# A change to a kernel

A Trainium2 kernel in Tile for eight cores. Each change is traced through the code before it is run; then its result is given, and at the end why.

## The reference

~~~python
import math
import jax, jax.numpy as jnp
from jax import lax
import numpy as np
D_MODEL = 1024
BATCH = 1
SEQ = 512
DEPTH = 2
N_MIXERS = 2
N_HEADS = 16
A_LATENT = 128
A_VHEAD = 64
IDX_HEADS = 8
IDX_DIM = 64
TOPK_MAX = 256
Q_BLOCK = 128
B_KV_HEADS = 2
B_HEAD_DIM = 64
WINDOW = 128
D_FF = ((8 * D_MODEL + 3 * 256 - 1) // (3 * 256)) * 256
REL_BUCKETS = 32
REL_MAX_DIST = 128
EPS = 1e-6
A_SIZES = [N_HEADS * A_LATENT, A_LATENT, IDX_HEADS * IDX_DIM, IDX_DIM, IDX_HEADS]
A_IN = sum(A_SIZES)
B_SIZES = [N_HEADS * B_HEAD_DIM, B_KV_HEADS * B_HEAD_DIM, B_KV_HEADS * B_HEAD_DIM]
B_IN = sum(B_SIZES)
N_A_LAYERS = (DEPTH + 1) // 2
N_B_LAYERS = DEPTH // 2
kernel_name = "hybrid_dsa_swa_sink_t5bias_swiglu"
def _split(proj, sizes):
    offs, o = [], 0
    for s in sizes[:-1]:
        o += s
        offs.append(o)
    return jnp.split(proj, offs, axis=-1)
def rms_norm(x, g):
    xf = x.astype(jnp.float32)
    y = xf * lax.rsqrt(jnp.mean(xf * xf, axis=-1, keepdims=True) + EPS)
    return (y * g.astype(jnp.float32)).astype(x.dtype)
def rel_bucket(rel):
    n = jnp.maximum(rel, 0)
    max_exact = REL_BUCKETS // 2
    nf = jnp.maximum(n, max_exact).astype(jnp.float32)
    large = max_exact + (jnp.log(nf / max_exact) / math.log(REL_MAX_DIST / max_exact)
                         * (REL_BUCKETS - max_exact)).astype(jnp.int32)
    large = jnp.minimum(large, REL_BUCKETS - 1)
    return jnp.where(n < max_exact, n, large)
def dsa_mixer(h, w_in, latent_g, w_uv, w_out, rel_bias):
    B, T, _ = h.shape
    H, R = N_HEADS, A_LATENT
    k_sel = min(TOPK_MAX, T // 4)
    nblk = T // Q_BLOCK
    q_lat, c_kv, q_idx, k_idx, w_idx = _split(h @ w_in, A_SIZES)
    q_lat = q_lat.reshape(B, T, H, R)
    q_idx = q_idx.reshape(B, T, IDX_HEADS, IDX_DIM)
    c_kv = rms_norm(c_kv, latent_g)
    w_idx = w_idx * (IDX_HEADS ** -0.5)
    def to_blocks(a):
        return jnp.moveaxis(a.reshape((B, nblk, Q_BLOCK) + a.shape[2:]), 1, 0)
    s_pos = jnp.arange(T)
    def block(args):
        i, qlb, qib, wib = args
        t_pos = i * Q_BLOCK + jnp.arange(Q_BLOCK)
        dots = jnp.einsum('bqjd,bsd->bqjs', qib, k_idx) * (IDX_DIM ** -0.5)
        score = jnp.einsum('bqj,bqjs->bqs', wib, jax.nn.relu(dots)).astype(jnp.float32)
        causal = s_pos[None, :] <= t_pos[:, None]
        score = jnp.where(causal[None], score, -jnp.inf)
        _, idx = lax.top_k(score, k_sel)
        valid = idx <= t_pos[None, :, None]
        kv = jax.vmap(lambda c, ix: c[ix])(c_kv, idx)
        logits = jnp.einsum('bqhr,bqkr->bhqk', qlb, kv).astype(jnp.float32) * (R ** -0.5)
        bias = rel_bias[rel_bucket(t_pos[None, :, None] - idx)]
        logits = logits + jnp.transpose(bias, (0, 3, 1, 2)).astype(jnp.float32)
        logits = jnp.where(valid[:, None], logits, -jnp.inf)
        p = jax.nn.softmax(logits, axis=-1).astype(kv.dtype)
        return jnp.einsum('bhqk,bqkr->bqhr', p, kv)
    o = lax.map(block, (jnp.arange(nblk), to_blocks(q_lat), to_blocks(q_idx), to_blocks(w_idx)))
    o = jnp.moveaxis(o, 0, 1).reshape(B, T, H, R)
    o = jnp.einsum('bthr,hrd->bthd', o, w_uv).reshape(B, T, H * A_VHEAD)
    return o @ w_out
def swa_mixer(h, w_in, b_in, sinks, w_out, b_out, rel_bias):
    B, T, _ = h.shape
    W, G, KV, Dh = WINDOW, N_HEADS // B_KV_HEADS, B_KV_HEADS, B_HEAD_DIM
    nb = T // W
    q, k, v = _split(h @ w_in + b_in, B_SIZES)
    q = q.reshape(B, nb, W, KV, G, Dh)
    k = k.reshape(B, nb, W, KV, Dh)
    v = v.reshape(B, nb, W, KV, Dh)
    def with_prev(a):
        prev = jnp.pad(a, ((0, 0), (1, 0), (0, 0), (0, 0), (0, 0)))[:, :-1]
        return jnp.concatenate([prev, a], axis=2)
    kk, vv = with_prev(k), with_prev(v)
    logits = jnp.einsum('bnqkgd,bnskd->bnkgqs', q, kk).astype(jnp.float32) * (Dh ** -0.5)
    rel = (W + jnp.arange(W))[:, None] - jnp.arange(2 * W)[None, :]
    in_win = (rel >= 0) & (rel < W)
    key_exists = (jnp.arange(nb)[:, None] * W + jnp.arange(2 * W)[None, :] - W) >= 0
    mask = in_win[None] & key_exists[:, None, :]
    bias = rel_bias[rel_bucket(rel)].reshape(W, 2 * W, KV, G)
    logits = logits + jnp.transpose(bias, (2, 3, 0, 1)).astype(jnp.float32)
    logits = jnp.where(mask[None, :, None, None], logits, -jnp.inf)
    sink = jnp.broadcast_to(sinks.reshape(KV, G)[None, None, :, :, None, None].astype(jnp.float32),
                            logits.shape[:-1] + (1,))
    p = jax.nn.softmax(jnp.concatenate([logits, sink], axis=-1), axis=-1)[..., :-1]
    o = jnp.einsum('bnkgqs,bnskd->bnqkgd', p.astype(vv.dtype), vv)
    return o.reshape(B, T, N_HEADS * Dh) @ w_out + b_out
def swiglu(h, w_gate_up, w_down):
    g, u = jnp.split(h @ w_gate_up, 2, axis=-1)
    return (jax.nn.silu(g) * u) @ w_down
def setup_float32(seed: int = 0) -> dict:
    key = jax.random.key(0)
    ks = jax.random.split(key, 20)
    f = jnp.float32
    def w(k, shape, fan_in):
        return jax.random.normal(k, shape, f) * (fan_in ** -0.5)
    def gain(k, shape):
        return 1.0 + 0.02 * jax.random.normal(k, shape, f)
    return {
        "x": jax.random.normal(ks[0], (BATCH, SEQ, D_MODEL), f),
        "rel_bias": 0.5 * jax.random.normal(ks[1], (REL_BUCKETS, N_HEADS), f),
        "attn_norm": gain(ks[2], (DEPTH, D_MODEL)),
        "ffn_norm": gain(ks[3], (DEPTH, D_MODEL)),
        "final_norm": gain(ks[4], (D_MODEL,)),
        "a_w_in": w(ks[5], (N_A_LAYERS, D_MODEL, A_IN), D_MODEL),
        "a_latent_norm": gain(ks[6], (N_A_LAYERS, A_LATENT)),
        "a_w_uv": w(ks[7], (N_A_LAYERS, N_HEADS, A_LATENT, A_VHEAD), A_LATENT),
        "a_w_out": w(ks[8], (N_A_LAYERS, N_HEADS * A_VHEAD, D_MODEL), N_HEADS * A_VHEAD),
        "b_w_in": w(ks[9], (N_B_LAYERS, D_MODEL, B_IN), D_MODEL),
        "b_b_in": 0.02 * jax.random.normal(ks[10], (N_B_LAYERS, B_IN), f),
        "b_sinks": 0.5 * jax.random.normal(ks[11], (N_B_LAYERS, N_HEADS), f),
        "b_w_out": w(ks[12], (N_B_LAYERS, N_HEADS * B_HEAD_DIM, D_MODEL), N_HEADS * B_HEAD_DIM),
        "b_b_out": 0.02 * jax.random.normal(ks[13], (N_B_LAYERS, D_MODEL), f),
        "ffn_w_gate_up": w(ks[14], (DEPTH, D_MODEL, 2 * D_FF), D_MODEL),
        "ffn_w_down": w(ks[15], (DEPTH, D_FF, D_MODEL), D_FF),
    }
def reference_float32(x, rel_bias, attn_norm, ffn_norm, final_norm,
              a_w_in, a_latent_norm, a_w_uv, a_w_out,
              b_w_in, b_b_in, b_sinks, b_w_out, b_b_out,
              ffn_w_gate_up, ffn_w_down):
    for layer in range(DEPTH):
        j = layer // N_MIXERS
        h = rms_norm(x, attn_norm[layer])
        if layer % N_MIXERS == 0:
            x = x + dsa_mixer(h, a_w_in[j], a_latent_norm[j], a_w_uv[j], a_w_out[j], rel_bias)
        else:
            x = x + swa_mixer(h, b_w_in[j], b_b_in[j], b_sinks[j], b_w_out[j], b_b_out[j], rel_bias)
        h = rms_norm(x, ffn_norm[layer])
        x = x + swiglu(h, ffn_w_gate_up[layer], ffn_w_down[layer])
    return rms_norm(x, final_norm)
_drawn_inputs = setup_float32
def setup_float32(seed=0):
    import zlib
    import numpy as np
    out = dict(_drawn_inputs(seed))
    spreads = {}
    factors = {'ffn_norm': 2.842,
     'final_norm': 8.289,
     'a_latent_norm': 6.796,
     'b_b_in': 21.914,
     'b_sinks': 31.51,
     'b_b_out': 18.451}
    for name, (base, spread) in spreads.items():
        noise = np.random.default_rng([zlib.crc32(name.encode()), seed]).standard_normal(out[name].shape)
        drawn = base * np.exp(spread * noise) if base else spread * noise
        out[name] = __import__('jax').numpy.asarray(drawn.astype(out[name].dtype))
    for name, factor in factors.items():
        out[name] = (out[name] * factor).astype(out[name].dtype)
    return out
def setup_inputs():
    return {k: jnp.asarray(v).astype(jnp.bfloat16) for k, v in setup_float32(0).items()}
def reference(**inputs):
    out = reference_float32(**{k: v.astype(jnp.float32) for k, v in inputs.items()})
    return jax.tree.map(lambda v: v.astype(jnp.bfloat16), out)
~~~

## The kernel

This version passes the check below. Parts that the changes do not touch are left out, as marked.

~~~python
import ml_dtypes
import numpy as np
import concourse.bass as bass
from concourse import mybir
G8 = [list(range(8))]
BF = mybir.dt.bfloat16
F32 = mybir.dt.float32
AF = mybir.ActivationFunctionType
ALU = mybir.AluOpType
AX = mybir.AxisListType
NEG = -1e30
DFF_C = 352
EPS = 1e-6
# ... lines 14 to 61 left out
class Plan:
    LAT = 0.16
    def __init__(self, slots):
        self.eng = {}
# ... lines 66 to 70 left out
    def add(self, gen, at=0.0, prio=None, first=None):
        self.run_list.append([gen, first, at, prio or (lambda: (0, 0))])
    def _start(self, rq):
# ... lines 74 to 80 left out
        ready = t
# ... lines 82 to 87 left out
        for e in rq["eng"]:
            t = max(t, self.eng.get(e, 0.0))
        rq["pick"] = None
        if rq["alt"]:
            rq["pick"] = min((max(t, self.eng.get(e, 0.0)) + d + rq["bias"].get(e, 0.0), e) for e, d in rq["alt"].items())[1]
            t = max(t, self.eng.get(rq["pick"], 0.0))
        return t, ready
    def _step(self, item, token):
        try:
            item[1] = item[0].send(token)
            item[1]["at"] = item[2]
        except StopIteration:
            self.run_list.remove(item)
    def go(self):
        for it in list(self.run_list):
            if it[1] is None:
                self._step(it, None)
            else:
                it[1]["at"] = it[2]
        while self.run_list:
            cands = []
            for it in self.run_list:
                s = self._start(it[1])
# ... lines 111 to 117 stand in the diff
                rq["eng"] = {rq["pick"]: rq["alt"][rq["pick"]]}
# ... lines 119 to 124 stand in the diff
                end = max(t + 0.55, self.eng.get("dma", 0.0)) + rq["dma"]
                self.eng["dma"] = end
                end += 0.3
            for tag in rq["alloc"]:
                s = self.slots[tag]
                k = min((v, k) for k, v in enumerate(s) if v is not None)[1]
                s[k] = None
                rq["held"].append((tag, k))
            for h in rq["free"]:
                for tag, k in h:
                    self.slots[tag][k] = end + self.LAT
            token = end + self.LAT
            if rq["sets"]:
                self.done[rq["sets"]] = token
            self._step(it, token)
def rq(eng, deps=(), alloc=(), held=None, free=(), sets=None, dma=0.0, alt=None, bias=None):
    return dict(eng=eng, deps=deps, alloc=list(alloc), held=[] if held is None else held, free=free, sets=sets, dma=dma, alt=alt, bias=bias or {})
def mm(n, cols=128):
    return n * max(0.035, 0.066 * cols / 128)
def act(cols):
    return (cols + 130) / 1200.0
def dve(cols):
    return (cols + 65) / 960.0
def kernel(tc, ins, outs):
    nc = tc.nc
    ins = {k: v[:] for k, v in ins.items()}
# ... lines 151 to 158 left out
    with tc.sbuf_pool(name="w", bufs=1) as wp, tc.sbuf_pool(name="s", bufs=1) as sp, \
            tc.psum_pool(name="pbig", bufs=1) as pbig, tc.psum_pool(name="pfl", bufs=1) as pfl, tc.manual_schedule():
        def big(slot, shape, dt=F32):
            if isinstance(slot, tuple):
                slot = slot[1]
            return pbig.tile(shape, dt, name=f"big{slot}", tag=f"b{slot}")
# ... lines 165 to 190 left out
        nc.gpsimd.dma_start(out=vec[:], in_=ins["attn_norm"].rearrange("l (k p) -> (l k) p", p=128))
        nc.gpsimd.dma_start(out=rbx[0:32, :], in_=ins["rel_bias"])
# ... lines 193 to 199 left out
        load_qi(nc.sync, 3)
        nc.gpsimd.dma_start(out=self_[:], in_=d_sel[:])
        nc.gpsimd.dma_start(out=latg[:], in_=ins["a_latent_norm"].to_broadcast([64, 128]))
        ident = eyes[:, 0:128]
        anti = eyes[:, 128:256]
# ... lines 205 to 211 stand in the diff
        w_uv = wp.tile([128, 2, 64], BF, name="w_uv")
        w_ao = wp.tile([128, 8, 128], BF, name="w_ao")
        w_bq = wp.tile([128, 8, 128], BF, name="w_bq")
        w_bkv = wp.tile([128, 8, 128], BF, name="w_bkv")
        sinkb = sp.tile([128, 2], BF, name="sinkb")
        w_bo = wp.tile([128, 8, 128], BF, name="w_bo")
        w_gu = [wp.tile([128, 8, 2, 384], BF, name=f"w_gu{l}") for l in range(2)]
        w_dn = [wp.tile([128, 3, 8, 128], BF, name=f"w_dn{l}") for l in range(2)]
        bwin = ins["b_w_in"][0].rearrange("(k p) f -> p k f", p=128)
        kx = sp.tile([128, 8, 64], F32, name="kx")
        kvx = sp.tile([128, 4, 128], BF, name="kvx")
        kvtx = sp.tile([128, 8, 64], BF, name="kvtx")
        hx0 = sp.tile([128, 8, 8, 16], BF, name="hx0")
        hx1 = sp.tile([128, 8, 8, 48], BF, name="hx1")
        mx1 = sp.tile([128, 8, 64], BF, name="mx1")
        mx2 = sp.tile([128, 8, 128], BF, name="mx2")
# ... lines 228 to 237 stand in the diff
                s = cc.sems[slot[0]]
                slot[0] += 1
                inc = cc.remote_dma_broadcast_einops(dst, src, remote_sem=s, **kw)
                cc.wait_inc(s, inc, acquire=[dst if acq is None else acq])
            qbd = fp.tile([128, 3, 2, 4, 16], F32, name="qbd")
            nc.vector.memset(qbd[:], 0.0)
            selw = fp.tile([128, 3, 240], F32, name="selw")
            nc.vector.memset(selw[:], 0.0)
            nc.gpsimd.memset(vec2[:], 0.0)
            own = bass.ds(pid * 128, 128)
# ... lines 248 to 253 stand in the diff
                nc.gpsimd.memset(w_gu[l][:, :, :, 352:384], 0.0)
            keep_warm(7)
            gps = big(2, [128, 16], BF)
            nc.tensor.transpose(gps[:], vec[:], ident[0:16, 0:16])
            gA = sp.tile([128, 16], F32, name="gA")
            nc.vector.tensor_copy(gA[:], gps[:])
            xps = [big(i, [128, 4, 64], BF) for i in range(2)]
            for k in range(8):
                nc.tensor.transpose(xps[k // 4][:, k % 4, :], xrow[:, 128 * k:128 * k + 128], ident[0:64, 0:64])
# ... lines 263 to 268 left out
            for i in range(2):
                nc.scalar.activation(sq0[:, hv[i]], xps[i][:], AF.Square)
                nc.vector.tensor_tensor(out=xg0[:, hv[i]], in0=xps[i][:], in1=gA[:, hv[i]].unsqueeze(2).to_broadcast([128, 4, 64]), op=ALU.mult)
            rs0 = fp.tile([128, 64], F32, name="rs0")
            for i in range(2):
                nc.scalar.copy(hh[:, hv[i]], xg0[:, hv[i]])
                nc.vector.tensor_tensor(out=hl[:, hv[i]], in0=xg0[:, hv[i]], in1=hh[:, hv[i]], op=ALU.subtract)
            sm0 = big(2, [128, 512])
# ... lines 277 to 286 stand in the diff
                for k in range(8):
                    nc.tensor.matmul(kps[:], lhsT=w_ki[:, k, :], rhs=h[:, k, :], start=(k == 0 and i == 0), stop=(k == 7 and i == 1))
            ki = fp.tile([128, 64], F32, name="ki")
            wT = fp.tile([8, 48], F32, name="wT")
            nc.vector.tensor_tensor(out=ki[0:64, :], in0=kps[0:64, :], in1=rs0[0:64, :], op=ALU.mult)
            gki = nc.vector.tensor_tensor(out=ki[64:128, :], in0=kps[0:64, :], in1=rs0[0:64, :], op=ALU.mult)
            send(kx[:], ki[:], repeat="R p f -> S p R f")
            h0 = fp.tile([128, 8, 64], BF, name="h0")
            gh0 = nc.vector.tensor_tensor(out=h0[:], in0=xg0[:], in1=rs0[:].unsqueeze(1).to_broadcast([128, 8, 64]), op=ALU.mult)
            h0a = fp.tile([128, 8, 16], BF, name="h0a")
            h0b = fp.tile([128, 8, 48], BF, name="h0b")
            nc.gpsimd.tensor_tensor(out=h0a[:], in0=xg0[:, :, 0:16], in1=rs0[:, 0:16].unsqueeze(1).to_broadcast([128, 8, 16]), op=ALU.mult)
            send(hx0[:], h0a[:], repeat="R p k t -> S p R k t")
            nc.scalar.copy(wT[:], kps[64:72, 16:64])
            def after(dma, g):
                tc.add_manual_dep(dma.ins, g.ins.name, mybir.DependencyInfo(mybir.DependencyClass.Sync, mybir.DependencyReason.DATA), reason="order the loads")
            after(nc.sync.dma_start(out=w_q[:], in_=win[:, :, bass.ds(pid * 256, 256)]), gki)
            qps = [big(4, [128, 48])[:], big(2, [128, 48])[:], big(5, [128, 48])[:], big(6, [128, 48])[:]]
            for c in range(4):
                for i, h in enumerate((hh, hl)):
# ... lines 307 to 339 left out
            cps = big(4, [64, 128])
# ... lines 341 to 362 left out
            def topk(key, sc, w, dst):
# ... lines 364 to 387 left out
                for i, d in enumerate((64, 32, 16, 8, 4, 2, 1)):
                    a, b = (mg[(i + e) % 2][:].rearrange("p (x two d) -> p two x d", two=2, d=d) for e in (0, 1))
                    t0 = t
                    for o, op in enumerate((ALU.max, ALU.min)):
                        t = yield rq({"DVE": 0.136}, [t0])
                        nc.vector.tensor_tensor(out=b[:, o], in0=a[:, 0], in1=a[:, 1], op=op)
                t = yield rq({"DVE": 0.2}, [t])
                q2 = sp.tile([32, 128], F32, name=f"q2{key}")
                nc.vector.tensor_copy(q2[:], mg[1][32:64, ::-1])
                t = yield rq({"DVE": 0.2}, [t])
                nc.vector.tensor_tensor(out=q2[:], in0=mg[1][0:32, :], in1=q2[:], op=ALU.max)
                t = yield rq({"DVE": 0.2}, [t])
                th = sp.tile([128, 1], F32, name=f"thr{key}")
                nc.vector.tensor_reduce(out=th[0:32, :], in_=q2[:], axis=AX.X, op=ALU.min)
                t = yield rq({"DVE": 0.14}, [t])
                nc.vector.tensor_copy(th[32:64, :], th[0:32, :])
                nc.vector.tensor_copy(th[64:128, :], th[0:64, :])
                t = yield rq({"DVE": (w / 2 + 66) / 960.0}, [t])
                msk = sp.tile([128, w], BF, name=f"msk{key}")
                nc.vector.tensor_scalar(out=msk[:], in0=sc[:], scalar1=th[:, 0:1], scalar2=NEG, op0=ALU.is_lt, op1=ALU.mult)
                t = yield rq({"Pool": 0.1}, [t], dma=0.2 * w / 32, sets=f"mask{key}")
                send(dst[:], msk[:], repeat="R (x t) f -> S (R t) x f", sizes={"x": 8, "t": 16})
            tk1 = topk(1, sc1, 64, mx1)
            tk2 = topk(2, sc2, 128, mx2)
# ... lines 412 to 422 stand in the diff
            sps1 = big(0, [128, 64])
            headsum(sps1, (0,), {0: 0})
            nc.vector.tensor_tensor(out=sc1[:], in0=sps1[:], in1=cm1[:], op=ALU.add)
            tk1_rq = tk1.send(0.0)
            kvps = big(3, [128, 64], BF)
            nc.tensor.transpose(kvps[:], kv[:], ident[0:64, 0:64])
            kvt = fp.tile([128, 64], BF, name="kvt")
            gkv = nc.scalar.copy(kvt[:], kvps[:])
            send(kvtx[:], kvt[:], repeat="R p f -> S p R f")
            send(kvx[:], kv[:], repeat="R (b t) f -> S (R t) b f", sizes={"b": 4, "t": 16})
            dots(5, 2, 256, 256, 1)
            dots(6, 1, 0, 384, 1)
            qp0 = big(4, [128, 2, 128])
            for h in range(2):
                for k in range(8):
                    nc.tensor.matmul(qp0[:, h, :].rearrange("p (r t) -> p r t", r=8), lhsT=w_q[:, k, 128 * h:128 * h + 128], rhs=hx0[:, :, k, :], start=(k == 0), stop=(k == 7))
            qT0 = sp.tile([128, 2, 128], BF, name="qT0")
            nc.scalar.mul(qT0[:], qp0[:], 128.0 ** -0.5)
            sps2 = big(2, [128, 128])
            headsum(sps2, (2, 1), {1: 0, 2: 1})
            for _ in range(14):
                tk1_rq = tk1.send(0.0)
            nc.gpsimd.tensor_tensor(out=h0b[:], in0=xg0[:, :, 16:64], in1=rs0[:, 16:64].unsqueeze(1).to_broadcast([128, 8, 48]), op=ALU.mult)
            send(hx1[:], h0b[:], repeat="R p k t -> S p R k t")
            kvT = sp.tile([128, 512], BF, name="kvT")
            kvT_v, kvtx_v = kvT[:].rearrange("p (b r t) -> p b r t", r=8, t=16), kvtx[:].rearrange("p r (b t) -> p b r t", b=4)
            nc.gpsimd.tensor_copy(kvT_v[:, 0:1], kvtx_v[:, 0:1])
# ... lines 450 to 455 stand in the diff
            rp = rpool.__enter__()
            rpool3 = tc.sbuf_pool(name="r3", bufs=3, reuse_waits="tile")
            rp3 = rpool3.__enter__()
            qB, kB, vB = {}, {}, {}
# ... lines 460 to 462 left out
            nc.vector.tensor_tensor(out=sc2[:], in0=sps2[:], in1=cm2[:], op=ALU.add)
            P = Plan({"big": 7})
# ... lines 465 to 472 left out
            def gated(out, in_, after=None):
                dma = nc.sync.dma_start(out=out, in_=in_)
# ... lines 475 to 480 left out
                tc.add_manual_dep(dma.ins, g.ins.name, mybir.DependencyInfo(mybir.DependencyClass.Sync, mybir.DependencyReason.DATA), reason="pace the weight loads")
            def loads():
# ... lines 483 to 496 left out
                parts += [(vec2[5:6, :], ins["b_b_in"][:, bass.ds(pid * 128, 128)]),
                          (vec2[6:7, 0:64], ins["b_b_in"][:, bass.ds(kvh * 64 + 1024, 64)]),
                          (vec2[7:8, 64:128], ins["b_b_in"][:, bass.ds(kvh * 64 + 1152, 64)])]
# ... lines 500 to 503 left out
                parts += [(w_bo[:, c:c + 4], ins["b_w_out"][0].rearrange("(k p) d -> p k d", p=128)[:, c:c + 4]) for c in (0, 4)]
# ... lines 505 to 507 left out
            gB = sp.tile([128, 8], F32, name="gB")
            bqs = sp.tile([128, 1], F32, name="bqs")
            def small_gains():
                for c, at, key in ((5, 2.0, "gN"), (8, 20.0, "gB")):
                    h = []
                    t = yield rq({"PE": 0.1}, [at], alloc=["big"], held=h)
                    ps = big(h[0], [128, 8], BF)
                    nc.tensor.transpose(ps[:, 0:c], vec2[0:c, :], ident[0:c, 0:c])
                    t = yield rq({"DVE": 0.2}, [t], free=[h], sets=key)
                    if c == 5:
                        nc.vector.tensor_copy(gB[:, 0:5], ps[:, 0:5])
                    else:
# ... lines 520 to 526 stand in the diff
                t = yield rq({"Pool": 0.1}, [t], dma=0.73)
                send(ovx[stage][b][:], ov[:], repeat="R p t -> S p R t")
                w = (w_ao, w_bo)[stage]
                h = []
                t = yield rq({"PE": mm(8 + (stage == 0))}, [t], alloc=["big"], held=h)
                ps = big(h[0], [128, 384])
                for c in range(8):
                    nc.tensor.matmul(ps[:, 0:128], lhsT=w[:, c, :], rhs=ovx[stage][b][:, c, :], start=(c == 0), stop=(c == 7 and stage == 1))
# ... lines 535 to 544 stand in the diff
                    r = either(128, [t])
                    t = yield r
                    copy(r, x[:], ps[:, 0:128])
# ... lines 548 to 580 stand in the diff
                if r["pick"] == "ACT":
                    nc.scalar.activation(sq[:], x[:], AF.Square)
                else:
                    nc.vector.tensor_tensor(out=sq[:], in0=x[:], in1=x[:], op=ALU.mult)
                t = yield rq({"PE": mm(1)}, [t])
                nc.tensor.matmul(ps[0:1, 128:256], lhsT=ones[:, 0:1], rhs=sq[:], start=True, stop=True)
                st = rp.tile([1, 128], F32, name="st", tag="st")
# ... lines 588 to 602 stand in the diff
                rc = rp.tile([128, 2], F32, name="rc", tag="rc")
                pr = [rp3.tile([128, 520], BF, name=f"pr{h}", tag=f"pr{h}") for h in range(2)]
                dg = [rp3.tile([128, 128], BF, name=f"dg{h}", tag=f"dg{h}") for h in range(2)]
                pt = [rp3.tile([128, 4, 128], BF, name=f"pt{h}", tag=f"pt{h}") for h in range(2)]
                n = cols.stop - cols.start
                tm, te, td, tt, tv = [0, 0], [0, 0], [0, 0], [0, 0], [0, 0]
                for h in range(2):
                    tm[h] = yield rq({"DVE": dve(n)}, [t[h]])
                    nc.vector.tensor_reduce(out=nm[:, h:h + 1], in_=lg[h][:, cols], axis=AX.X, op=ALU.max, negate=True)
                for h in range(2):
                    te[h] = yield rq({"ACT": act(n) + 0.1}, [tm[h]])
                    nc.scalar.activation(pr[h][:, cols], lg[h][:, cols], AF.Exp, bias=nm[:, h:h + 1], accum_out=sm[:, h:h + 1])
                for h in range(2):
                    td[h] = yield rq({"DVE": 0.08}, [te[h]])
                    nc.vector.reciprocal(rc[:, h:h + 1], sm[:, h:h + 1])
                    r = rq({}, [td[h]], alt={"DVE": 0.17, "ACT": 0.2})
                    td[h] = yield r
                    if r["pick"] == "ACT":
                        nc.scalar.activation(dg[h][:], ident, AF.Copy, scale=rc[:, h:h + 1])
                    else:
                        nc.vector.tensor_scalar(out=dg[h][:], in0=ident, scalar1=rc[:, h:h + 1], scalar2=None, op0=ALU.mult)
# ... lines 624 to 627 left out
                for h in range(2):
                    src = lg[h][:, 0:128 * m].rearrange("p (c t) -> p c t", c=m)
# ... lines 630 to 635 left out
            def attn_a(b):
# ... lines 637 to 667 left out
                for h in range(2):
                    t = yield rq({"PE": mm(nk)}, [tv[h]])
                    for j in range(nk):
                        nc.tensor.matmul(lg[h][:, 0:128], lhsT=kvx[:, j, :], rhs=pt[h][:, j], start=(j == 0), stop=(j == nk - 1))
                    r = either(128, [t])
                    to[h] = yield r
                    copy(r, oT[h][:], lg[h][:, 0:128])
                t = yield rq({"PE": mm(2)}, to)
                for h in range(2):
                    nc.tensor.matmul(lg[0][64 * h:64 * h + 64, 256:384], lhsT=w_uv[:, h, :], rhs=oT[h][:], start=True, stop=True)
                r = either(128, [t], free=[hl_])
                t = yield r
                ov = rp3.tile([128, 128], BF, name="ov", tag="ov")
                copy(r, ov[:], lg[0][:, 256:384])
                return (yield from spread_out(0, b, ov, t))
            def ffn(l, b, t, ts):
                ag = agx[2 * l][b]
                hg = []
                tj = [0, 0]
                for f in range(3):
                    tj[0] = yield rq({"PE": mm(8)}, [t], alloc=["big", "big"] if f == 0 else [], held=hg)
                    if f == 0:
# ... lines 690 to 739 stand in the diff
                hq = []
                tq = yield rq({"PE": mm(8)}, [t, "gB"], alloc=["big", "big"], held=hq)
                qp = big(hq[0], [128, 128])
                kp = big(hq[1], [128, 3, 128])
                def proj(w, out):
                    for k in range(8):
                        nc.tensor.matmul(out, lhsT=w[:, k, :], rhs=ag[:, k, :], start=(k == 0), stop=(k == 7))
# ... lines 747 to 756 stand in the diff
                tk_ = yield rq({"DVE": 0.2}, [tk_, ts])
                ks = rp.tile([128, 128], F32, name="ks", tag="ks")
                nc.vector.tensor_tensor(out=ks[:], in0=kp[:, 0, :], in1=rb[:], op=ALU.mult)
                t1 = yield rq({"ACT": 0.4}, [tq])
                for h in range(2):
                    hp = slice(64 * h, 64 * h + 64)
                    nc.scalar.activation(qB[b][hp, h, :], qs[hp, :], AF.Identity, bias=bqs[hp, 0:1], scale=0.125)
                kB[b] = sp.tile([128, 128], BF, name=f"kB{b}")
                r = rq({}, [tk_], alt={"DVE": 0.13, "Pool": 0.35})
                t3 = yield r
                vt = rp.tile([128, 128], BF, name="vt", tag="vt")
                (nc.vector if r["pick"] == "DVE" else nc.gpsimd).tensor_scalar(out=vt[64:128, :], in0=ks[64:128, :], scalar1=gB[64:128, 7:8], scalar2=None, op0=ALU.add)
                t2 = yield rq({"DVE": 0.27}, [tk_])
                for h in range(2):
                    nc.vector.tensor_scalar(out=kB[b][64 * h:64 * h + 64, :], in0=ks[0:64, :], scalar1=gB[0:64, 6:7], scalar2=None, op0=ALU.add)
                t3 = yield rq({"PE": 0.06}, [t3])
                nc.tensor.matmul(kp[:, 2, 0:64], lhsT=vt[64:128, :], rhs=ident[64:128, 64:128], start=True, stop=True)
                t3 = yield rq({"DVE": 0.15}, [t3], free=[hq], sets=f"kv{b}")
                vB[b] = sp.tile([128, 64], BF, name=f"vB{b}")
                nc.vector.tensor_copy(vB[b][:], kp[:, 2, 0:64])
# ... lines 777 to 781 left out
                for h in range(2):
                    tl[h] = yield rq({"PE": mm(2 * len(kbs)) + 0.03}, [t1, t2] + ([f"kv{b - 1}"] if b else []), alloc=[] if h else ["big", "big"], held=hl_)
                    lg.append(big(hl_[h], [128, 512]))
# ... lines 785 to 788 left out
                    nc.tensor.matmul(lg[h][:, 256:257], lhsT=ident, rhs=sinkb[:, h:h + 1], start=True, stop=True)
                pt, tv = yield from softmax(lg, slice(o0, 257), tl, [128 * (kb - b + 1) for kb in kbs])
                t = yield rq({"PE": mm(2 * len(kbs))}, tv + [t3])
                for h in range(2):
                    for i, kb in enumerate(kbs):
                        nc.tensor.matmul(lg[0][64 * h:64 * h + 64, 384:512], lhsT=vB[kb][:], rhs=pt[h][:, i], start=(i == 0), stop=(i == len(kbs) - 1))
                r = either(128, [t], free=[hl_])
                t = yield r
# ... lines 797 to 818 stand in the diff
                stage[b] = 1
                tt = yield from residual(0, b, *y)
                stage[b] = 2
                y = yield from ffn(0, b, *tt)
                stage[b] = 3
                tt = yield from residual(1, b, *y)
                stage[b] = 4
                y = yield from attn_b(b, *tt)
                stage[b] = 5
                tt = yield from residual(2, b, *y)
# ... lines 829 to 837 stand in the diff
            P.eng["DVE"] = 0.2
            P.add(loads())
            P.add(tk1, prio=lambda: (-2, 0), first=tk1_rq)
            P.add(tk2, prio=lambda: (-1, 0))
            P.add(small_gains())
            for b in range(4):
                P.add(chain(b), prio=rank(b))
# ... lines 845 to 847 left out
~~~

## The check

Each version is built for the chip and then run in the instruction-level simulator with its race detector on. The run must end, and the outputs must be finite and agree with the reference within bounds. A version can fail by a data race, a semaphore race, a deadlock, NaN or inf, wrong values, a read of memory that it has not written, or a refusal by the build. The simulator fills memory that was never written with NaN and refuses most reads of bytes that still belong to an earlier tile. Tile gives a tile its slot at its first write; tiles of one tag take their slots in the order in which the code first writes them, while other ready work may be reordered; a deadlock over slots is found when the kernel is built. The race detector takes semaphore waits and drains, with what follows from them, as order. Queue order serves between TensorE's matmuls and transposes, except in the row-tile case below; on another engine it does not order a compute instruction's write after an earlier compute instruction's read, whatever the distance. It also counts as data races, when nothing orders them, two engines on one PSUM bank and 32-partition quadrant, reads included; two matmuls from different row tiles of one tiling mode into one bank and quadrant; and two Pool instructions in which different Q7 cores both read or both write the same 16 partitions, the cores being counted from each operand's start partition. A wait on an engine's compute instruction covers its earlier compute instructions. Most reads of SBUF or PSUM bytes last written under another tensor's name are refused, padding included.

## Change 1, to the kernel above

~~~diff
--- before.py
+++ after.py
@@ -111,7 +111,7 @@
                 if s is not None:
                     cands.append((s[0], s[1], it))
             lim = min(c[0] for c in cands) + self.slack
-            t, _, it = min((c for c in cands if c[0] <= lim), key=lambda c: (c[2][3](), c[0], c[1]))
+            t, ready, it = min((c for c in cands if c[0] <= lim), key=lambda c: (c[2][3](), c[0], c[1]))
             rq = it[1]
             end = t
             if rq["pick"]:
@@ -119,6 +119,8 @@
             if "PE" in rq["eng"] and self.fill:
                 self.fill(t - self.eng.get("PE", 0.0))
             for e, d in rq["eng"].items():
+                if e == "PE" and ready > self.eng.get("PE", 0.0) - 0.1:
+                    d += 0.11
                 self.eng[e] = t + d
                 end = max(end, t + d)
             if rq["dma"]:
@@ -205,7 +207,7 @@
         perm = eyes[:, 256:384]
         nc.vector.memset(rbx[32:33, :], NEG)
         ones = sp.tile([128, 128], BF, name="ones")
-        nc.vector.memset(ones[:], 1.0)
+        nc.vector.memset(ones[:], 1.0 / 1024)
         epsc = sp.tile([128, 1], F32, name="epsc")
         nc.vector.memset(epsc[:], EPS)
         vec2 = sp.tile([8, 128], BF, name="vec2")
@@ -228,10 +230,10 @@
         ovx = [[sp.tile([128, 8, 128], BF, name=f"ovx{b}") for b in range(4)]] * 2
         acx = [[[sp.tile([128, 8, 128], BF, name=f"acx{b}_{f}") for f in range(3)] for b in range(4)]] * 2
         agx = [[sp.tile([128, 8, 128], BF, name=f"agx{b}") for b in range(4)]] * 3
-        ssx = [[sp.tile([8, 128], F32, name=f"ssx{s}_{b}") for b in range(4)] for s in range(4)]
-        ox = agx[0]
-        outsx = [kx[:], kvx[:], kvtx[:], hx0[:], hx1[:], mx1[:], mx2[:]] + [t[:] for r in ovx[:1] + agx[:1] + ssx for t in r] + [t[:] for r in acx[0] for t in r]
-        NS = 7 + 8 + 24 + 12 + 16 + 4
+        ssx = [[sp.tile([8, 128], F32, name=f"ssx{s}_{b}") for b in range(4)] for s in range(3)]
+        ox = [sp.tile([128, 8, 130], BF, name=f"ox{b}") for b in range(4)]
+        outsx = [kx[:], kvx[:], kvtx[:], hx0[:], hx1[:], mx1[:], mx2[:]] + [t[:] for r in ovx[:1] + agx[:1] + ssx + [ox] for t in r] + [t[:] for r in acx[0] for t in r]
+        NS = 7 + 8 + 24 + 12 + 12 + 4
         with tc.collective(replica_groups=G8, shared_outs=outsx, sems=NS) as cc:
             slot = [0]
             def send(dst, src, acq=None, **kw):
@@ -248,6 +250,8 @@
             nc.gpsimd.dma_start(out=vec2[0:2, :], in_=ins["ffn_norm"][:, own])
             nc.gpsimd.dma_start(out=vec2[2:3, :], in_=ins["attn_norm"][1:2, own])
             nc.gpsimd.dma_start(out=vec2[3:4, :], in_=ins["final_norm"][own].rearrange("(o p) -> o p", o=1))
+            gfin = sp.tile([128, 128], BF, name="gfin")
+            nc.gpsimd.dma_start(out=gfin[:], in_=ins["final_norm"][own].rearrange("(o p) -> o p", o=1).to_broadcast([128, 128]))
             nc.gpsimd.dma_start(out=vec2[4:5, :], in_=ins["b_b_out"][:, own])
             nc.gpsimd.dma_start(out=sinkb[:], in_=ins["b_sinks"].to_broadcast([128, 2]))
             for l in range(2):
@@ -277,10 +281,10 @@
             ss0 = sm0[:, 0:64]
             for k in range(8):
                 nc.tensor.matmul(ss0, lhsT=ones[:], rhs=sq0[:, k, :], start=(k == 0), stop=(k == 7))
-            def rstd(out, ss, d):
-                nc.scalar.activation(out, ss, AF.Ln, scale=1.0 / d, bias=epsc[0:ss.shape[0], 0:1])
+            def rstd(out, mean):
+                nc.scalar.activation(out, mean, AF.Ln, bias=epsc[0:mean.shape[0], 0:1])
                 nc.scalar.activation(out, out, AF.Exp, scale=-0.5)
-            rstd(rs0[:], ss0, 1024)
+            rstd(rs0[:], ss0)
             kps = big(3, [72, 64])
             keep_warm(1)
             for i, h in enumerate((hh, hl)):
@@ -412,11 +416,12 @@
             tk1_rq = tk1.send(None)
             csq = fp.tile([64, 128], F32, name="csq")
             css = fp.tile([64, 1], F32, name="css")
-            nc.scalar.activation(csq[:], cps[:], AF.Square, accum_out=css[:])
+            nc.scalar.activation(csq[:], cps[:], AF.Square, scale=128.0 ** -0.5, accum_out=css[:])
             dots(5, 0, 0, 128, 1)
             dots(6, 0, 128, 128, 0)
             crs = fp.tile([64, 1], F32, name="crs")
-            rstd(crs[:], css[:], 128)
+            rstd(crs[:], css[:])
+            nc.scalar.preload_act_table_set("exp_and_others")
             kv = fp.tile([64, 128], BF, name="kv")
             nc.vector.scalar_tensor_tensor(out=kv[:], in0=cps[:], scalar=crs[:, 0:1], in1=latg[:], op0=ALU.mult, op1=ALU.mult)
             dots(1, 2, 0, 256, 1)
@@ -450,6 +455,10 @@
             nc.gpsimd.tensor_copy(kvT_v[:, 1:4], kvtx_v[:, 1:4])
             ones32 = sp.tile([8, 128], F32, name="ones32")
             nc.gpsimd.memset(ones32[:], 1.0)
+            mhalf = sp.tile([128, 1], F32, name="mhalf")
+            nc.gpsimd.memset(mhalf[:], -0.5)
+            id32 = sp.tile([128, 128], F32, name="id32")
+            nc.gpsimd.tensor_copy(id32[:], ident)
             xT = [None] * 4
             fpool.__exit__(None, None, None)
             rpool = tc.sbuf_pool(name="r", bufs=4, reuse_waits="tile")
@@ -520,7 +529,7 @@
                         nc.vector.tensor_copy(gB[:, 5:8], ps[:, 5:8])
                         nc.vector.tensor_scalar(out=bqs[:], in0=gB[:, 5:6], scalar1=0.125, scalar2=None, op0=ALU.mult)
             def either(n, deps, **kw):
-                return rq({}, deps, alt={"ACT": act(n), "DVE": dve(n)}, **kw)
+                return rq({}, deps, alt={"ACT": act(n), "DVE": dve(n)}, bias={"DVE": 0.0}, **kw)
             def copy(r, out, in_):
                 (nc.scalar.copy if r["pick"] == "ACT" else nc.vector.tensor_copy)(out, in_)
             def spread_out(stage, b, ov, t):
@@ -535,10 +544,6 @@
                 if stage == 0:
                     nc.tensor.matmul(ps[:, 0:128], lhsT=xo[:, b, :], rhs=perm, start=False, stop=True)
                 return ps, h, t
-            def nat(ap):
-                return ap.rearrange("p (t r) -> p r t", r=8)
-            def rot(ap):
-                return ap.rearrange("p (r t) -> p r t", r=8)
             def residual(stage, b, ps, h, t):
                 x = sp.tile([128, 128], F32, name=f"x{stage}_{b}")
                 if stage == 0:
@@ -548,33 +553,20 @@
                 elif stage == 2:
                     t = yield rq({"DVE": 0.2}, [t, "gN"])
                     nc.vector.scalar_tensor_tensor(out=x[:], in0=ps[:, 0:128], scalar=gB[:, 4:5], in1=xT[b][:], op0=ALU.add, op1=ALU.add)
-                elif stage == 1:
+                else:
                     t = yield rq({"DVE": 0.2}, [t])
                     nc.vector.tensor_tensor(out=x[:], in0=ps[:, 0:128], in1=xT[b][:], op=ALU.add)
-                else:
-                    t = yield rq({"DVE": 0.2}, [t])
-                    nc.vector.tensor_tensor(out=nat(x[:]), in0=rot(ps[:, 0:128]), in1=rot(xT[b][:]), op=ALU.add)
                 xT[b] = x
-                g = gB[:, (0, 2, 1, 3)[stage]:(0, 2, 1, 3)[stage] + 1]
+                g = gB[:, (0, 2, 1)[stage]:(0, 2, 1)[stage] + 1]
                 xg = rp.tile([128, 128], BF, name="xg", tag="xg")
-                r = rq({}, [t, "gN"], alt={"ACT": 0.2, "DVE": 0.13, "Pool": 0.35})
+                r = rq({}, [t, "gN"], alt={"ACT": 0.3, "DVE": 0.2, "Pool": 0.38})
                 tx = yield r
                 if r["pick"] == "ACT":
                     nc.scalar.activation(xg[:], x[:], AF.Copy, scale=g)
                 else:
                     (nc.vector if r["pick"] == "DVE" else nc.gpsimd).tensor_scalar(out=xg[:], in0=x[:], scalar1=g, scalar2=None, op0=ALU.mult)
-                if stage < 3:
-                    tx = yield rq({"Pool": 0.1}, [tx], dma=0.73)
-                    send(agx[stage][b][:], xg[:], repeat="R p t -> S p R t")
-                else:
-                    tx = yield rq({"PE": mm(1)}, [tx])
-                    nc.tensor.matmul(ps[:, 256:384], lhsT=xg[:], rhs=ident, start=True, stop=True)
-                    r = either(128, [tx])
-                    tx = yield r
-                    orow = rp.tile([128, 128], BF, name="orow", tag="orow")
-                    copy(r, orow[:], ps[:, 256:384])
-                    tx = yield rq({"Pool": 0.1}, [tx], dma=0.73)
-                    send(ox[b][:], orow[:], repeat="R p f -> S p R f")
+                tx = yield rq({"Pool": 0.1}, [tx], dma=0.73)
+                send(agx[stage][b][:], xg[:], repeat="R p t -> S p R t")
                 sq = rp.tile([128, 128], BF, name="sq", tag="sq")
                 r = rq({}, [t], alt={"ACT": 0.2, "DVE": 0.2})
                 t = yield r
@@ -588,15 +580,24 @@
                 r = either(128, [t], free=[h])
                 t = yield r
                 copy(r, st[:], ps[0:1, 128:256])
-                ts = yield rq({"Pool": 0.1}, [t], dma=0.1)
+                ts = yield rq({"Pool": 0.1}, [t], dma=0.02)
                 send(ssx[stage][b][:], st[:], repeat="R p t -> S (R p) t")
                 return tx, ts
-            def total(stage, b, out):
-                nc.tensor.matmul(out, lhsT=ones32[:], rhs=ssx[stage][b][:], start=True, stop=True)
-            def inv_rms(tot):
+            def inv_rms(stage, b, ps, c, ts):
+                ts = yield rq({"PE": 0.1}, [ts])
+                nc.tensor.matmul(ps[:, c, 0:1], lhsT=ssx[stage][b][:], rhs=ones32[:, 0:1], start=True, stop=True)
+                ts = yield rq({"DVE": 0.08}, [ts])
+                rs = rp.tile([128, 1], F32, name="rs", tag="rs")
+                nc.vector.tensor_scalar(out=rs[:], in0=ps[:, c, 0:1], scalar1=EPS, scalar2=None, op0=ALU.add)
+                ts = yield rq({"Pool": 0.45}, [ts])
+                nc.gpsimd.tensor_tensor(out=rs[:], in0=rs[:], in1=mhalf[:], op=ALU.pow)
+                ts = yield rq({"PE": 0.27}, [ts])
+                nc.tensor.matmul(ps[:, c, :], lhsT=rs[:].to_broadcast([128, 128]), rhs=id32[:], start=True, stop=True)
+                r = either(128, [ts])
+                ts = yield r
                 rb = rp3.tile([128, 128], F32, name="rb", tag="rb")
-                rstd(rb[:], tot, 1024)
-                return rb
+                copy(r, rb[:], ps[:, c, :])
+                return rb, ts
             def softmax(lg, cols, t, cs):
                 nm = rp.tile([128, 2], F32, name="nm", tag="nm")
                 sm = rp.tile([128, 2], F32, name="sm_", tag="sm_")
@@ -690,50 +691,51 @@
                         ps = [big(hg[i], [128, 4, 128]) for i in range(2)]
                     for k in range(8):
                         nc.tensor.matmul(ps[0][:, f, :], lhsT=w_gu[l][:, k, 0, 128 * f:128 * f + 128], rhs=ag[:, k, :], start=(k == 0), stop=(k == 7))
-                ts = yield rq({"PE": 0.27}, [ts])
-                total(2 * l, b, ps[0][:, 3, :])
-                ts = yield rq({"ACT": 2 * act(128)}, [ts])
-                rb = inv_rms(ps[0][:, 3, :])
-                rb3 = rb[:].unsqueeze(1).to_broadcast([128, 3, 128])
+                rb, ts = yield from inv_rms(2 * l, b, ps[0], 3, ts)
                 th = rp3.tile([128, 3, 128], F32, name="th", tag="th")
                 gs = rp3.tile([128, 3, 128], F32, name="gs", tag="gs")
+                ac = rp3.tile([128, 3, 128], BF, name="ac", tag="ac")
+                groups = ((0, 2), (2, 3))
+                tu = [0, 0, 0]
                 for f in range(3):
-                    tj[1] = yield rq({"PE": mm(8)}, [])
+                    tu[f] = yield rq({"PE": mm(8)}, [])
                     for k in range(8):
                         nc.tensor.matmul(ps[1][:, f, :], lhsT=w_gu[l][:, k, 1, 128 * f:128 * f + 128], rhs=ag[:, k, :], start=(k == 0), stop=(k == 7))
-                    if f == 0:
-                        tg = yield rq({"DVE": dve(384)}, [tj[0], ts])
-                        nc.vector.tensor_tensor(out=gs[:], in0=ps[0][:, 0:3], in1=rb3, op=ALU.mult)
-                    elif f == 1:
-                        t1 = yield rq({"ACT": act(384)}, [tg])
-                        nc.scalar.activation(th[:], gs[:], AF.Exp, scale=-1.0)
-                t1 = yield rq({"DVE": 0.28}, [t1])
-                nc.vector.tensor_scalar(out=th[:], in0=th[:], scalar1=1e18, scalar2=None, op0=ALU.min)
-                t1 = yield rq({"ACT": 2 * act(384)}, [t1])
-                nc.scalar.activation(th[:], th[:], AF.Ln, bias=1.0)
-                nc.scalar.activation(th[:], th[:], AF.Exp, scale=-1.0)
-                tu = yield rq({"DVE": dve(384)}, [tj[1], ts], free=[hg])
-                us = rp3.tile([128, 3, 128], F32, name="us", tag="us")
-                nc.vector.tensor_tensor(out=us[:], in0=ps[1][:, 0:3], in1=rb3, op=ALU.mult)
-                r = rq({}, [tg, tu], alt={"DVE": dve(384), "Pool": 0.85})
-                tu = yield r
-                (nc.vector if r["pick"] == "DVE" else nc.gpsimd).tensor_tensor(out=us[:], in0=us[:], in1=gs[:], op=ALU.mult)
-                r = rq({}, [t1, tu], alt={"DVE": dve(384), "Pool": 0.85})
-                t = yield r
-                ac = rp3.tile([128, 3, 128], BF, name="ac", tag="ac")
-                (nc.vector if r["pick"] == "DVE" else nc.gpsimd).tensor_tensor(out=ac[:], in0=th[:], in1=us[:], op=ALU.mult)
+                    if f < len(groups):
+                        i, j = groups[f]
+                        n = 128 * (j - i)
+                        rbj = rb[:].unsqueeze(1).to_broadcast([128, j - i, 128])
+                        t1 = yield rq({"DVE": dve(n)}, [tj[0], ts])
+                        nc.vector.scalar_tensor_tensor(out=gs[:, i:j], in0=ps[0][:, i:j], scalar=0.5, in1=rbj, op0=ALU.mult, op1=ALU.mult)
+                        t2 = yield rq({"ACT": act(n)}, [t1])
+                        nc.scalar.activation(th[:, i:j], gs[:, i:j], AF.Tanh)
+                        r = rq({}, [t1], alt={"DVE": dve(n), "Pool": 0.15 + 0.0022 * n})
+                        t1 = yield r
+                        (nc.vector if r["pick"] == "DVE" else nc.gpsimd).tensor_tensor(out=gs[:, i:j], in0=gs[:, i:j], in1=rbj, op=ALU.mult)
+                        t2 = yield rq({"DVE": dve(n)}, [t1, t2], sets=f"sl{l}{b}{f}")
+                        nc.vector.scalar_tensor_tensor(out=gs[:, i:j], in0=th[:, i:j], scalar=1.0, in1=gs[:, i:j], op0=ALU.add, op1=ALU.mult)
                 tf = [0, 0, 0]
-                for f in range(3):
-                    tf[f] = yield rq({"Pool": 0.1}, [t], dma=0.73)
-                    send(acx[l][b][f][:], ac[:, f, :], repeat="R p t -> S p R t")
+                for g, (i, j) in enumerate(groups):
+                    t = yield rq({"DVE": dve(128 * (j - i))}, [f"sl{l}{b}{g}", tu[j - 1]], free=[hg] if j == 3 else [])
+                    nc.vector.tensor_tensor(out=ac[:, i:j], in0=ps[1][:, i:j], in1=gs[:, i:j], op=ALU.mult)
+                    for f in range(i, j):
+                        q = 128 if f < 2 else 96
+                        tf[f] = yield rq({"Pool": 0.1}, [t], dma=0.73 * q / 128)
+                        send(acx[l][b][f][0:q], ac[0:q, f, :], repeat="R p t -> S p R t")
                 h = []
                 for f in range(3):
                     q = 128 if f < 2 else 96
-                    t = yield rq({"PE": mm(8)}, [tf[f]], alloc=[] if f else ["big"], held=h)
+                    t = yield rq({"PE": mm(8) + (0.27 if l and f == 0 else 0)}, [tf[f]], alloc=[] if f else ["big"], held=h)
                     if f == 0:
                         y = big(h[0], [128, 384])
+                        if l:
+                            nc.tensor.matmul(y[:, 0:128], lhsT=xT[b][:], rhs=id32[:], start=True, stop=False)
                     for c in range(8):
-                        nc.tensor.matmul(y[:, 0:128], lhsT=w_dn[l][0:q, f, c, :], rhs=acx[l][b][f][0:q, c, :], start=(f == 0 and c == 0), stop=(f == 2 and c == 7))
+                        at, end = f == 0 and c == 0, f == 2 and c == 7
+                        if l:
+                            nc.tensor.matmul(y[:, 0:128], lhsT=acx[l][b][f][0:q, c, :], rhs=w_dn[l][0:q, f, c, :], start=False, stop=end)
+                        else:
+                            nc.tensor.matmul(y[:, 0:128], lhsT=w_dn[l][0:q, f, c, :], rhs=acx[l][b][f][0:q, c, :], start=at, stop=end)
                 return y, h, t
             def attn_b(b, t, ts):
                 ag = agx[1][b]
@@ -747,10 +749,7 @@
                 proj(w_bq, qp[:])
                 tk_ = yield rq({"PE": mm(8)}, [])
                 proj(w_bkv, kp[:, 0, :])
-                ts = yield rq({"PE": 0.27}, [ts])
-                total(1, b, kp[:, 1, :])
-                ts = yield rq({"ACT": 2 * act(128)}, [ts])
-                rb = inv_rms(kp[:, 1, :])
+                rb, ts = yield from inv_rms(1, b, kp, 1, ts)
                 tq = yield rq({"DVE": 0.2}, [tq, ts])
                 qs = rp.tile([128, 128], F32, name="qs", tag="qs")
                 nc.vector.tensor_tensor(out=qs[:], in0=qp[:], in1=rb[:], op=ALU.mult)
@@ -797,22 +796,28 @@
                 ov = rp3.tile([128, 128], BF, name="ov", tag="ov")
                 copy(r, ov[:], lg[0][:, 384:512])
                 return (yield from spread_out(1, b, ov, t))
-            def final(b, t, ts):
-                h = []
-                ts = yield rq({"PE": 0.1}, [ts], alloc=["big"], held=h)
-                ps = big(h[0], [128, 8])
-                nc.tensor.matmul(ps[:, 0:1], lhsT=ssx[3][b][:], rhs=ones32[:, 0:1], start=True, stop=True)
-                ts = yield rq({"ACT": 0.2}, [ts], free=[h])
+            def final(b, ps, h, t):
+                orow = rp.tile([128, 130], BF, name="orow", tag="orow")
+                sq = rp.tile([128, 128], BF, name="sq", tag="sq")
+                t1 = yield rq({"ACT": 0.3}, [t])
+                nc.scalar.activation(sq[:], ps[:, 0:128], AF.Square, scale=1.0 / 32, accum_out=orow[:, 128:130].bitcast(F32))
+                t2 = yield rq({"DVE": 0.2}, [t], free=[h])
+                nc.vector.tensor_tensor(out=orow[:, 0:128], in0=ps[:, 0:128], in1=gfin[:], op=ALU.mult)
+                t = yield rq({"Pool": 0.1}, [t1, t2], dma=0.74)
+                send(ox[b][:], orow[:], repeat="R p f -> S p R f")
+                t = yield rq({"DVE": 0.25}, [t])
                 rs = rp.tile([128, 1], F32, name="rs", tag="rs")
-                rstd(rs[:], ps[:, 0:1], 1024)
-                ob = rp3.tile([128, 1024], BF, name="ob", tag="ob")
-                src = ox[b][:].rearrange("p r f -> p (r f)")
-                t1 = yield rq({"ACT": act(448)}, [t, ts])
-                nc.scalar.activation(ob[:, 0:448], src[:, 0:448], AF.Copy, scale=rs[:, 0:1])
-                t2 = yield rq({"DVE": dve(576) / 2 + 0.05}, [t, ts])
-                nc.vector.tensor_scalar(out=ob[:, 448:1024], in0=src[:, 448:1024], scalar1=rs[:, 0:1], scalar2=None, op0=ALU.mult)
+                nc.vector.tensor_reduce(out=rs[:], in_=ox[b][:, :, 128:130].bitcast(F32).rearrange("p r o -> p (r o)"), axis=AX.X, op=ALU.add)
+                t = yield rq({"Pool": 0.5}, [t])
+                nc.gpsimd.tensor_scalar(out=rs[:], in0=rs[:], scalar1=EPS, scalar2=None, op0=ALU.add)
+                nc.gpsimd.tensor_tensor(out=rs[:], in0=rs[:], in1=mhalf[:], op=ALU.pow)
+                ob = rp3.tile([128, 8, 128], BF, name="ob", tag="ob")
+                t1 = yield rq({"ACT": act(384)}, [t])
+                nc.scalar.activation(ob[:, 0:3], ox[b][:, 0:3, 0:128], AF.Copy, scale=rs[:, 0:1])
+                t2 = yield rq({"DVE": dve(640) / 2 + 0.05}, [t])
+                nc.vector.tensor_scalar(out=ob[:, 3:8], in0=ox[b][:, 3:8, 0:128], scalar1=rs[:, 0:1], scalar2=None, op0=ALU.mult)
                 yield rq({"SP": 0.1}, [t1, t2])
-                nc.sync.dma_start(out=outs[0][0, 128 * b:128 * b + 128, :], in_=ob[:])
+                nc.sync.dma_start(out=outs[0][0, 128 * b:128 * b + 128, :].rearrange("(t r) d -> r t d", r=8), in_=ob[:].rearrange("p r f -> p (r f)"))
             stage = [0] * 4
             def chain(b):
                 y = yield from attn_a(b)
@@ -829,9 +834,7 @@
                 stage[b] = 6
                 y = yield from ffn(1, b, *tt)
                 stage[b] = 7
-                tt = yield from residual(3, b, *y)
-                stage[b] = 8
-                yield from final(b, *tt)
+                yield from final(b, *y)
             def rank(b):
                 return lambda: (stage[b] // 2, b)
             P.done["hank"] = 0.0
~~~

### Trace

1. Hunks in order.
   - `go` keeps `ready` and adds 0.11 to some PE costs (planner only).
   - `ones` becomes 1/1024.
   - `ssx` shrinks to 3 stages, `ox` becomes its own [128, 8, 130] BF tiles, and `NS` changes.
   - `gfin` is loaded by DMA.
   - `rstd` loses its divisor; `css` gets its scale inside the Square; an ACT table preload is added.
   - `mhalf` and `id32` are added.
   - `either` gains a bias.
   - `residual` loses stage 3; `nat` and `rot` go.
   - `inv_rms` now uses two matmuls, DVE, Pool `pow` and a copy.
   - `ffn` goes to tanh in two groups, with an identity residual and swapped operands for l=1.
   - `final` is rewritten, and the chain ends in it.

2. Planner. Candidates are `(s[0], s[1], it)`, so `t, ready, it` unpacks three. `lim` and the key are unchanged. `bias={"DVE": 0.0}` matches the parameter of `rq`, and the printed calls of `either` pass only `free`. This changes emission order and nothing else.

3. Means. 1/1024 is exact in bf16. `ss0` sums 1024 squares times 1/1024, so `rstd(rs0[:], ss0)` gets the mean. For `css`, (x·128^-0.5)² summed over 128 gives the mean. In `residual`, `ones[:, 0:1]` gives each core's share; `ones32` is still 1.0, so eight shares sum to the mean. Another use of `ones` could stand in left-out lines; none is visible.

4. Semaphores. One send each for kx, hx0, kvtx, kvx, hx1, mx1, mx2 is 7. `ovx` 2·4=8, `acx` 2·4·3=24, `agx` 3·4=12, `ssx` 3·4=12, `ox` 4. That is 67, equal to `7 + 8 + 24 + 12 + 12 + 4`. No slot is shared or missing. `agx` and `ssx` are now indexed by stages 0 to 2 only, and `2 * l` is 0 or 2.

5. Are reused remote buffers still safe, now that the sends go out in two groups? A peer writes `agx` for the next stage only after its `y`, which needs `acx[l][b][2]` from every core. That send waits on `[f"sl{l}{b}{g}", tu[j - 1]]` with j=3, and its data comes from `ps[1][:, 2]`, written by the last read of `ag`. So the peer's overwrite follows that read. `acx` for l=1 follows `agx[2]` from everyone, hence all l=0 reads. Partitions 96 to 127 of f=2 are neither sent nor read: both sides use `0:q` with q=96.

6. `inv_rms`. The first matmul has lhsT [8,128] and rhs [8,1], out [128,1]: the token's mean on its partition. DVE adds EPS into `rs`, Pool raises it to -0.5 (both inputs in SBUF, all starting at partition 0). The second has lhsT `rs` broadcast and rhs `id32`: out[m,n] = rs[n], the layout `rb` needs. Does start=True here damage other sums in the bank? The Trainium skill's PSUM page says the first matmul clears bits over the whole bank but not data. Gate groups f=0..2 have already ended, likewise `kp[:, 0, :]`, so nothing open is lost. The DVE read and the rewrite of column 0 are joined through `rs`, and Tile orders engine pairs on one bank.

7. First writes. `mhalf` and `id32` are written by Pool before the Plan starts. `gfin` is written by its DMA on the queue, from a [1,128] view broadcast to 128 rows, as `latg` is formed. All are tracked tiles.

8. Silu. gs = 0.5·g·rb; th = tanh(gs); gs·rb; (th+1)·gs = silu(g)·rb; times `ps[1]` gives silu(g)·u. The Pool overwrite of gs follows the ACT read as a tracked WAR. `groups` gives [0:2] at f=0 and [2:3] at f=1. The names `sl{l}{b}0` and `sl{l}{b}1` are set before they are asked for. Each DVE form has at most one PSUM tensor. tanh and exp both stand in `exp_and_others`, and no Ln follows the preload in the printed code.

9. Slots. Each `ffn` holds two of 7 bigs until the last `ac` write, so at most three chains hold gs, th and rb together: three bufs. `hg` is freed at the yield of the last `ps[1]` read, which is emitted before another chain can take the slot. `rs` is short-lived, with four bufs for four chains. In `final` `free=[h]` sits on the DVE read, but the ACT read of `ps` was emitted earlier, so both precede any new tile of that tag.

10. Residual by identity. lhsT `xT[b]` [feature, token], rhs `id32`: out[token, feature], start=True, stop=False. Then `acx` [q, token] against `w_dn[l][0:q, f, c, :]` [q, feature] adds, stop on f=2, c=7. fp32 and bf16 inputs share the fp32 accumulator. The bank receives no other start meanwhile.

11. Token order. The removed stage 3 moved column r·16+t to t·8+r. Rows are now r·16+t, and the output view `"(t r) d -> r t d"` walks r, then t, matching partition order. The shapes are [8,16,1024] and [128,1024]: equal counts in the same flat order. Would the DMA builder refuse the differing ranks? The Trainium skill does not say; the partition side steps through dim 0 only, which is the legal form.

12. `ox` packing. Column 128 of 130 bf16 is byte 256, and the row pitch is 260 bytes, so the F32 view is 4-byte aligned for every r, stride 65. `accum_out` is [128,1] F32, the sum of (x/32)² = that core's share of the mean. The reduce takes 8 values. `"p r o -> p (r o)"` merges a size-1 dim, harmless if the builder ignores its step. The fp32 bits travel as bf16 in a plain copy; a low half may look like a NaN pattern, but no arithmetic is done on it as bf16. Reads of 0:128 exclude it. Pool's add and `pow` on `rs` have the same cores and a tracked dependence.

13. Final values. `gfin` multiplies own features before sending; rank r supplies features 128r..128r+127, and `ob` flattens `p (r f)` in that order. Columns 0:3 by ACT and 3:8 by DVE cover all 8 ranks.

14. Space. `ox` adds 8320 bytes, `gfin` 256, `id32` 512; removed are four `ssx` (2048), four `x3` (2048) and three `us` (4608). Net growth is near nothing.

15. Weighing. No race, cycle or wrong index follows from the printed lines. What remains are builder questions, Pool `pow`, the preload call, the merged size-1 dim and the DMA ranks, and a finite check on the packed bits. The riskiest new access is the F32 view inside `ox`, closed by alignment (256 + 260r) and by `send(ox[b][:], ...)` ahead of its reader. The forecast is a pass.

Verdict before the run: it passes the check (chance of passing: 69 in 100).

### Result

The version produced NaN or inf.

~~~text
concourse.bass_interp.WorkerFailure: Worker process crashed during simulation: 2 (exit code 1), 4 (exit code 1), 5 (exit code 1)
Worker 2 raised bass_rust.NonfiniteError: orow_2014 has 1 nan elements, 0.006009615384615385%
(The other workers' errors are in this exception's `raised`, and on stderr.)
~~~

## Trying a fix

Step 12 saw it and step 15 left it open. Worker 2's 1 nan is 1/16640 of the [128, 130] BF `orow`: a low half of the F32 sum, read as bf16 by `send`. Making `orow` and `ox` F32 keeps every word finite, since its upper half is then finite bf16 data.

~~~diff
--- before.py
+++ after.py
@@ -232,5 +232,5 @@
         agx = [[sp.tile([128, 8, 128], BF, name=f"agx{b}") for b in range(4)]] * 3
         ssx = [[sp.tile([8, 128], F32, name=f"ssx{s}_{b}") for b in range(4)] for s in range(3)]
-        ox = [sp.tile([128, 8, 130], BF, name=f"ox{b}") for b in range(4)]
+        ox = [sp.tile([128, 8, 65], F32, name=f"ox{b}") for b in range(4)]
         outsx = [kx[:], kvx[:], kvtx[:], hx0[:], hx1[:], mx1[:], mx2[:]] + [t[:] for r in ovx[:1] + agx[:1] + ssx + [ox] for t in r] + [t[:] for r in acx[0] for t in r]
         NS = 7 + 8 + 24 + 12 + 12 + 4
@@ -798,15 +798,16 @@
                 return (yield from spread_out(1, b, ov, t))
             def final(b, ps, h, t):
-                orow = rp.tile([128, 130], BF, name="orow", tag="orow")
+                orow = rp.tile([128, 65], F32, name="orow", tag="orow")
+                oxb = ox[b][:].bitcast(BF)
                 sq = rp.tile([128, 128], BF, name="sq", tag="sq")
                 t1 = yield rq({"ACT": 0.3}, [t])
-                nc.scalar.activation(sq[:], ps[:, 0:128], AF.Square, scale=1.0 / 32, accum_out=orow[:, 128:130].bitcast(F32))
+                nc.scalar.activation(sq[:], ps[:, 0:128], AF.Square, scale=1.0 / 32, accum_out=orow[:, 64:65])
                 t2 = yield rq({"DVE": 0.2}, [t], free=[h])
-                nc.vector.tensor_tensor(out=orow[:, 0:128], in0=ps[:, 0:128], in1=gfin[:], op=ALU.mult)
+                nc.vector.tensor_tensor(out=orow[:].bitcast(BF)[:, 0:128], in0=ps[:, 0:128], in1=gfin[:], op=ALU.mult)
                 t = yield rq({"Pool": 0.1}, [t1, t2], dma=0.74)
                 send(ox[b][:], orow[:], repeat="R p f -> S p R f")
                 t = yield rq({"DVE": 0.25}, [t])
                 rs = rp.tile([128, 1], F32, name="rs", tag="rs")
-                nc.vector.tensor_reduce(out=rs[:], in_=ox[b][:, :, 128:130].bitcast(F32).rearrange("p r o -> p (r o)"), axis=AX.X, op=ALU.add)
+                nc.vector.tensor_reduce(out=rs[:], in_=ox[b][:, :, 64:65].rearrange("p r o -> p (r o)"), axis=AX.X, op=ALU.add)
                 t = yield rq({"Pool": 0.5}, [t])
                 nc.gpsimd.tensor_scalar(out=rs[:], in0=rs[:], scalar1=EPS, scalar2=None, op0=ALU.add)
@@ -814,7 +815,7 @@
                 ob = rp3.tile([128, 8, 128], BF, name="ob", tag="ob")
                 t1 = yield rq({"ACT": act(384)}, [t])
-                nc.scalar.activation(ob[:, 0:3], ox[b][:, 0:3, 0:128], AF.Copy, scale=rs[:, 0:1])
+                nc.scalar.activation(ob[:, 0:3], oxb[:, 0:3, 0:128], AF.Copy, scale=rs[:, 0:1])
                 t2 = yield rq({"DVE": dve(640) / 2 + 0.05}, [t])
-                nc.vector.tensor_scalar(out=ob[:, 3:8], in0=ox[b][:, 3:8, 0:128], scalar1=rs[:, 0:1], scalar2=None, op0=ALU.mult)
+                nc.vector.tensor_scalar(out=ob[:, 3:8], in0=oxb[:, 3:8, 0:128], scalar1=rs[:, 0:1], scalar2=None, op0=ALU.mult)
                 yield rq({"SP": 0.1}, [t1, t2])
                 nc.sync.dma_start(out=outs[0][0, 128 * b:128 * b + 128, :].rearrange("(t r) d -> r t d", r=8), in_=ob[:].rearrange("p r f -> p (r f)"))
~~~

Each F32 word sent is either the finite sum or two finite bf16 products, so no NaN exponent can arise. Bytes, space, semaphore counts and send order stay the same. The new risk is the wide-to-narrow `bitcast` of whole tiles, where only the opposite direction is printed. Work after the first `orow` send may still hide a fault, such as the output layout or a race. The weight is on a pass. Chance of passing: 80 in 100.

The patched version passed the check.

The pass confirms that nothing on the path through `orow` and `ox` is now rejected, nor anything behind it; it was not run on a chip. The patch quiets the check: the same bytes travel, as F32 words, so nothing is given up. The first cause's "read as bf16 by `send`" is an inference, since the message names the tile but no instruction or column. No run tested the `oxb` reads alone.

## Why change 1 failed

The rule, inferred from the message and the passing patch, is that the simulator refuses a send such as this one that reads a NaN pattern as bf16, even where the bits are only carried. Before the change the sum of squares travelled apart, through the fp32 `st` and `ssx[3]`, and `orow` held only real bf16 values. Only the checker objects: in the code the send copies bf16 to bf16 with no cast, and the reader takes the same bits back as F32.

The trace in hindsight. Step 12 closed the point wrongly: "a low half may look like a NaN pattern, but no arithmetic is done on it as bf16". It assumed that only arithmetic brings in the finite check. The check lists "NaN or inf" among the failures without limiting it to the outputs, and `orow` is declared BF and sent whole by `send(ox[b][:], orow[:], ...)`. Counting would have shown the size of the risk: four blocks on eight cores make 32 tiles of 128 low halves, 4096 in all. For evenly spread bits about 1 in 258 is a NaN pattern, so a run with none is very unlikely.

Step 15 named "a finite check on the packed bits" among the open questions, then took alignment and the send ahead of the reader as what closes the riskiest access. Neither says anything of the value.

The builder doubts of step 15, on Pool `pow`, the preload call, the merged size-1 dim and the DMA ranks, did not fail: they stay in the patched version, the merged dim now over `ox[b][:, :, 64:65]`. The counts of steps 4 and 14 hold. Step 2 was too narrow in saying that only emission order changes: the planned times also steer which engine `rq["pick"]` names, though no fault came of it.

To carry over. When a change packs fp32 bits into columns of a bf16 tile, ask what the low half reads as in bf16 and how many such words there are, since this simulator rejected a NaN pattern even where the bits are only carried.
